# A change to a kernel

A Trainium2 kernel in Tile for eight cores. Each change is traced through the code before it is run; then its result is given, and at the end why.

## The reference

~~~python
import jax, jax.numpy as jnp
from jax import lax
import numpy as np
D_MODEL = 1024
BATCH = 1
SEQ = 2048
DEPTH = 1
MIX_W = D_MODEL
POOL_W = MIX_W // 2
POOL_GROUPS = 4
POOL_GC = POOL_W // POOL_GROUPS
POOL_WINDOWS = (2, 4, 8, 16)
RWKV_C = MIX_W - POOL_W
HEAD_N = 64
N_HEAD = RWKV_C // HEAD_N
DECAY_LORA = 64
ICLR_LORA = 64
GATE_LORA = 128
SHIFT_COLS = 3 * RWKV_C + DECAY_LORA + ICLR_LORA + GATE_LORA
IN_COLS = POOL_W + SHIFT_COLS
D_FF = ((8 * D_MODEL // 3 + 255) // 256) * 256
RMS_EPS = 1e-6
GN_EPS = 64e-5
kernel_name = "hybrid_pool_rwkv7_adaln_block"
def _rmsnorm(x, g):
    xf = x.astype(jnp.float32)
    y = xf * lax.rsqrt(jnp.mean(xf * xf, axis=-1, keepdims=True) + RMS_EPS)
    return (y * g.astype(jnp.float32)).astype(x.dtype)
def _modulate(h, shift, scale):
    return h * (1.0 + scale[:, None, :]) + shift[:, None, :]
def _token_shift(z):
    return jnp.pad(z, ((0, 0), (1, 0), (0, 0)))[:, :-1]
def _pool_mixer(u, pool_w, pool_scale):
    B, T, _ = u.shape
    uf = u.astype(jnp.float32).reshape(B, T, POOL_GROUPS, POOL_GC)
    cs = jnp.cumsum(uf, axis=1)
    t = jnp.arange(T)
    pooled = []
    for gi, w in enumerate(POOL_WINDOWS):
        csg = cs[:, :, gi]
        prev = jnp.pad(csg, ((0, 0), (w, 0), (0, 0)))[:, :T]
        cnt = jnp.minimum(t + 1, w).astype(jnp.float32)[None, :, None]
        pooled.append((csg - prev) / cnt)
    d = (jnp.stack(pooled, axis=2) - uf).astype(u.dtype)
    y = jnp.einsum('btgc,gcd->btgd', d, pool_w).reshape(B, T, POOL_W)
    return y * pool_scale
def _rwkv7_step(S, inp):
    r, w, k, v, a_vec, b_vec = inp
    sa = jnp.einsum('bhij,bhj->bhi', S, a_vec)
    S = S * w[:, :, None, :] + sa[..., None] * b_vec[:, :, None, :] + v[..., None] * k[:, :, None, :]
    y = jnp.einsum('bhij,bhj->bhi', S, r)
    return S, y
def _rwkv7_mixer(z, w0, w_decay_up, a0, w_iclr_up, w_gate_up, k_k, k_a, r_k, lnx_w, lnx_b):
    B, T, _ = z.shape
    f32 = jnp.float32
    cuts = np.cumsum([RWKV_C, RWKV_C, RWKV_C, DECAY_LORA, ICLR_LORA])
    r, k, v, xw, xa, xg = jnp.split(z, [int(i) for i in cuts], axis=-1)
    w_log = -jax.nn.softplus(-(w0 + jnp.tanh(xw) @ w_decay_up)) - 0.5
    decay = jnp.exp(-jnp.exp(w_log.astype(f32)))
    a = jax.nn.sigmoid(a0 + xa @ w_iclr_up)
    g = jax.nn.sigmoid(xg) @ w_gate_up
    heads = lambda t_: t_.astype(f32).reshape(B, T, N_HEAD, HEAD_N)
    kk = heads(k * k_k)
    kk = kk / jnp.maximum(jnp.sqrt(jnp.sum(kk * kk, axis=-1, keepdims=True)), 1e-12)
    k = k * (1.0 + (a - 1.0) * k_a)
    rh, kh, vh, wh, ah = heads(r), heads(k), heads(v), heads(decay), heads(a)
    tm = lambda t_: jnp.moveaxis(t_, 1, 0)
    S0 = jnp.zeros((B, N_HEAD, HEAD_N, HEAD_N), f32)
    _, y = lax.scan(_rwkv7_step, S0, (tm(rh), tm(wh), tm(kh), tm(vh), tm(-kk), tm(kk * ah)))
    y = jnp.moveaxis(y, 0, 1)
    mu = jnp.mean(y, axis=-1, keepdims=True)
    var = jnp.mean(jnp.square(y - mu), axis=-1, keepdims=True)
    yn = ((y - mu) * lax.rsqrt(var + GN_EPS)).reshape(B, T, RWKV_C) * lnx_w + lnx_b
    bonus = jnp.sum(rh * kh * r_k.astype(f32).reshape(N_HEAD, HEAD_N), axis=-1, keepdims=True) * vh
    out = (yn + bonus.reshape(B, T, RWKV_C)) * g
    return out.astype(z.dtype)
def setup_float32(seed: int = 0) -> dict:
    key = jax.random.key(0)
    ks = iter(jax.random.split(key, 32))
    f32 = jnp.float32
    nrm = lambda shape, s: jax.random.normal(next(ks), shape, f32) * s
    uni = lambda shape, lo, hi: jax.random.uniform(next(ks), shape, f32, lo, hi)
    L, D, C = DEPTH, D_MODEL, RWKV_C
    return {
        "x": nrm((BATCH, SEQ, D), 1.0),
        "c": nrm((BATCH, D), 1.0),
        "ada_w": nrm((L, D, 6 * D), D ** -0.5),
        "ada_b": nrm((L, 6 * D), 0.02),
        "norm1_g": 1.0 + nrm((L, D), 0.02),
        "w_in": nrm((L, D, IN_COLS), D ** -0.5),
        "mu_shift": uni((L, SHIFT_COLS), 0.05, 0.95),
        "pool_w": nrm((L, POOL_GROUPS, POOL_GC, POOL_GC), POOL_GC ** -0.5),
        "pool_scale": 1.0 + nrm((L, POOL_W), 0.1),
        "w0": uni((L, C), -6.0, -1.0),
        "w_decay_up": nrm((L, DECAY_LORA, C), 0.5 * DECAY_LORA ** -0.5),
        "a0": nrm((L, C), 0.1),
        "w_iclr_up": nrm((L, ICLR_LORA, C), 0.5 * ICLR_LORA ** -0.5),
        "w_gate_up": nrm((L, GATE_LORA, C), GATE_LORA ** -0.5),
        "k_k": 0.85 + nrm((L, C), 0.02),
        "k_a": 1.0 + nrm((L, C), 0.02),
        "r_k": nrm((L, C), 0.1),
        "lnx_w": 1.0 + nrm((L, C), 0.02),
        "lnx_b": nrm((L, C), 0.02),
        "w_out": nrm((L, MIX_W, D), MIX_W ** -0.5),
        "norm2_g": 1.0 + nrm((L, D), 0.02),
        "w_ffn_gu": nrm((L, D, 2 * D_FF), D ** -0.5),
        "w_ffn_down": nrm((L, D_FF, D), D_FF ** -0.5),
        "final_g": 1.0 + nrm((D,), 0.02),
    }
def reference_float32(x, c, ada_w, ada_b, norm1_g, w_in, mu_shift, pool_w, pool_scale, w0, w_decay_up, a0,
              w_iclr_up, w_gate_up, k_k, k_a, r_k, lnx_w, lnx_b, w_out, norm2_g, w_ffn_gu,
              w_ffn_down, final_g):
    c_act = jax.nn.silu(c)
    for i in range(DEPTH):
        mod = c_act @ ada_w[i] + ada_b[i]
        sh1, sc1, g1, sh2, sc2, g2 = jnp.split(mod, 6, axis=-1)
        h = _modulate(_rmsnorm(x, norm1_g[i]), sh1, sc1)
        z = h @ w_in[i]
        u_pool = z[..., :POOL_W]
        zr = z[..., POOL_W:]
        zr = zr + (_token_shift(zr) - zr) * mu_shift[i]
        y_pool = _pool_mixer(u_pool, pool_w[i], pool_scale[i])
        y_rwkv = _rwkv7_mixer(zr, w0[i], w_decay_up[i], a0[i], w_iclr_up[i], w_gate_up[i],
                              k_k[i], k_a[i], r_k[i], lnx_w[i], lnx_b[i])
        mix = jnp.concatenate([y_pool, y_rwkv], axis=-1) @ w_out[i]
        x = x + g1[:, None, :] * mix
        h2 = _modulate(_rmsnorm(x, norm2_g[i]), sh2, sc2)
        gate, up = jnp.split(h2 @ w_ffn_gu[i], 2, axis=-1)
        x = x + g2[:, None, :] * ((jax.nn.silu(gate) * up) @ w_ffn_down[i])
    return _rmsnorm(x, final_g)
_drawn_inputs = setup_float32
def setup_float32(seed=0):
    import zlib
    import numpy as np
    out = dict(_drawn_inputs(seed))
    spreads = {}
    factors = {'norm1_g': 4.846,
     'w_decay_up': 10.176,
     'a0': 5.698,
     'k_a': 3.525,
     'lnx_w': 200.0,
     'lnx_b': 200.0,
     'norm2_g': 20.513,
     'final_g': 24.374,
     'pool_scale': 6.029,
     'k_k': 64.0}
    for name, (base, spread) in spreads.items():
        noise = np.random.default_rng([zlib.crc32(name.encode()), seed]).standard_normal(out[name].shape)
        drawn = base * np.exp(spread * noise) if base else spread * noise
        out[name] = __import__('jax').numpy.asarray(drawn.astype(out[name].dtype))
    for name, factor in factors.items():
        out[name] = (out[name] * factor).astype(out[name].dtype)
    return out
def setup_inputs():
    return {k: jnp.asarray(v).astype(jnp.bfloat16) for k, v in setup_float32(0).items()}
def reference(**inputs):
    out = reference_float32(**{k: v.astype(jnp.float32) for k, v in inputs.items()})
    return jax.tree.map(lambda v: v.astype(jnp.bfloat16), out)
~~~

## The kernel

This version passes the check below.

~~~python
import ml_dtypes
import numpy as np
import concourse.bass as bass
import concourse.tile as tile
from concourse import mybir
from concourse.libnrt import PhysicalAddress, get_dma_mask_from_physical, logical_to_physical_core_id
BF = mybir.dt.bfloat16
F32 = mybir.dt.float32
AF = mybir.ActivationFunctionType
ALU = mybir.AluOpType
NCORE = 8
GROUPS = [list(range(NCORE))]
D = 1024
KD = 8
T = 2048
NT = T // NCORE
HALO = 16
NX = NT + HALO
POOL_W = 512
RC = 512
NP = 4
NCH = NT // 64
NU = NP * NCH
FF = 2816
NF = FF // 128
FA = 2
FB = 16
WINDOWS = (2, 4, 8, 16)
LAM = float(np.exp(-0.5))
RMS_EPS = 1e-6
GN_EPS = 64e-5
def input_shard_spec():
    return {}
def _bf(a):
    return np.ascontiguousarray(np.asarray(a, np.float32).astype(ml_dtypes.bfloat16))
def _constants():
    ident = np.eye(128)
    blk = np.kron(np.eye(2), np.ones((64, 64)))
    ones = np.ones((128, 128))
    ci = np.concatenate([np.eye(64) - 1.0 / 64] * 2, axis=0)
    r = np.arange(64)
    strict = (r[:, None] < r[None, :]).astype(np.float32)
    incl = (r[:, None] <= r[None, :]).astype(np.float32)
    low = (r[:, None] > r[None, :]).astype(np.float32)
    m = np.concatenate([-0.5 * strict, -0.5 * incl, strict, incl, -0.5 * low], axis=1)
    mask = np.concatenate([m, m], axis=0)
    reset = np.ones((128, NT))
    reset[:, ::64] = 0.0
    eye2 = np.concatenate([np.eye(64)] * 2, axis=0)
    sel = np.kron(np.eye(2), np.ones((64, 1)))
    return _bf(np.concatenate([ident, ones, ci, mask, reset, eye2, sel, blk], axis=1))
def _percore():
    tab = np.zeros((NCORE, 80), np.float32)
    for c in range(NCORE):
        tab[c, 0] = 1.0 if c > 0 else 0.0
        for q in range(7):
            tab[c, 1 + q] = 1.0 if q < c else 0.0
            tab[c, 65 + q] = 0.0 if q < c else 1.0
    return tab
def _poolfix():
    tab = np.zeros((NCORE, 64), np.float32)
    for c in range(NCORE):
        for g, w in enumerate(WINDOWS):
            for t in range(16):
                tab[c, g * 16 + t] = 1.0 / min(c * NT + t + 1, w)
    return tab
def kernel(tc, ins, outs):
    nc = tc.nc
    out = outs[0]
    pid = nc.partition_id()
    V, S, P, G, Q = nc.vector, nc.scalar, nc.tensor, nc.gpsimd, nc.sync
    cst_np = _constants()
    NCST = cst_np.shape[1]
    cst_d = nc.inline_tensor(cst_np, name="cst")
    core_d = nc.inline_tensor(_percore(), name="pcore")
    pfix_d = nc.inline_tensor(_poolfix(), name="pfix")
    x = ins["x"][0]
    ada_w = ins["ada_w"][0]
    w_in = ins["w_in"][0]
    from contextlib import ExitStack
    ctx = ExitStack()
    with ctx:
        cp = ctx.enter_context(tc.sbuf_pool(name="cp", bufs=1))
        ps = ctx.enter_context(tc.psum_pool(name="ps", bufs=1))
        gup = ExitStack()
        wgp = gup.enter_context(tc.sbuf_pool(name="wgp", bufs=1, side="right"))
        def psum(tag, shape, dt=F32):
            return ps.tile(shape, dt, name=tag, tag=tag, bufs={"a": 3, "b": 5}[tag])
        def ct(shape, dt, name):
            return cp.tile(shape, dt, name=name)
        cst = ct([128, NCST], BF, "cst")
        off = [0]
        def cut(n):
            off[0] += n
            return cst[:, off[0] - n:off[0]]
        ident, ones, ci, mask, reset, eye2, sel, blk = cut(128), cut(128), cut(64), cut(320), cut(NT), cut(64), cut(2), cut(128)
        pcore = ct([128, 80], F32, "pcore")
        pfix = ct([128, 64], F32, "pfix")
        par = ct([128, 80], F32, "par")
        xT = ct([128, KD, NT], BF, "xT")
        mixT = ct([128, KD, NT], BF, "mixT")
        gm1 = ct([128, 8], F32, "gm1")
        sh1 = ct([128, 8], F32, "sh1")
        m2 = ct([128, NCORE, 4], F32, "m2")
        m2s = ct([128, 4], F32, "m2s")
        two = ct([1, 1], BF, "two")
        g2b = ct([128, D], BF, "g2b")
        gm2 = ct([128, 8], F32, "gm2")
        mh = ct([128, 1], F32, "mh")
        w_out = wgp.tile([128, KD, D], BF, name="w_out")
        guA = wgp.tile([128, KD, 2, FA * 128], BF, name="guA")
        zctx = ExitStack()
        zp = zctx.enter_context(tc.sbuf_pool(name="zp", bufs=1))
        def zt(shape, dt, name, bufs=1):
            return zp.tile(shape, dt, name=name, tag=name, bufs=bufs)
        zwctx = ExitStack()
        zwp = zwctx.enter_context(tc.sbuf_pool(name="zw", bufs=1, side="right"))
        def zw(shape, dt, name, bufs=1):
            return zwp.tile(shape, dt, name=name, tag=name, bufs=bufs)
        win = zw([128, KD, POOL_W + 3 * RC + 256], BF, "win")
        sxctx = ExitStack()
        sxp = sxctx.enter_context(tc.sbuf_pool(name="sx", bufs=1, side="right"))
        def sx(shape, dt, name, bufs=1):
            return sxp.tile(shape, dt, name=name, tag=name, bufs=bufs)
        LC = POOL_W + 3 * RC
        xr = sx([128, 2, D], BF, "xr")
        xh = sx([HALO, D], BF, "xh")
        ada = sx([128, KD, 6, 128], BF, "ada")
        stc = sx([8, 128], BF, "stc")
        stg = sx([128, 128], BF, "stg")
        adab = sx([1, 6, 128], BF, "adab")
        adar = ada_w.rearrange("(k p) n -> p k n", p=128)
        winr = w_in.rearrange("(k p) n -> p k n", p=128)
        hb = ((pid + 7) % 8) * NT + (NT - HALO)
        S.dma_start(out=stc[:], in_=ins["c"].rearrange("a (n p) -> (a n) p", p=128))
        S.dma_start(out=cst[:, 0:128], in_=cst_d[:, 0:128])
        for j in (0, 1):
            Q.dma_start(out=ada[:, :, j, :], in_=adar[:, :, bass.ds(pid * 128 + j * D, 128)])
        Q.dma_start(out=xh[:], in_=x[bass.ds(hb, HALO), :])
        Q.dma_start(out=xr[:], in_=x[bass.ds(pid * NT, NT), :].rearrange("(b p) d -> p b d", p=128))
        G.dma_start(out=adab[:], in_=ins["ada_b"].rearrange("a (j n) -> a j n", j=6)[:, :, bass.ds(pid * 128, 128)])
        G.dma_start(out=pcore[:], in_=core_d[bass.ds(pid, 1), :].broadcast_to([128, 80]))
        Q.dma_start(out=cst[:, 128:], in_=cst_d[:, 128:])
        cact = zt([128, 8], BF, "cact")
        cth = zt([128, 8], F32, "cth")
        ptc = psum("b", [128, 8], BF)
        P.transpose(ptc[:], stc[:], ident[0:8, 0:8])
        S.activation(cth[:], ptc[:], AF.Tanh, scale=0.5)
        V.scalar_tensor_tensor(cact[:], cth[:], 1.0, ptc[:], ALU.add, ALU.mult)
        row = 0
        prow = {}
        for i, (nm, n) in enumerate((("norm1_g", 8), ("mu_shift", 14), ("w0", 4), ("a0", 4), ("k_k", 4), ("k_a", 4), ("r_k", 4),
                                     ("norm2_g", 8), ("pool_scale", 4), ("lnx_w", 4), ("lnx_b", 4))):
            prow[nm] = row
            (S if i % 2 else Q).dma_start(out=stg[row:row + n, :], in_=ins[nm].rearrange("a (n p) -> (a n) p", p=128))
            row += n
        npar = row
        wdec = zt([128, 2, RC], BF, "wdec")
        wgt = zt([128, RC], BF, "wgt")
        pw = zt([128, 4, 128], BF, "pw")
        V.memset(wdec[64:128, 0, :], 0.0)
        V.memset(wdec[0:64, 1, :], 0.0)
        G.dma_start(out=wdec[0:64, 0, :], in_=ins["w_decay_up"][0])
        G.dma_start(out=wdec[64:128, 1, :], in_=ins["w_iclr_up"][0])
        G.dma_start(out=wgt[:], in_=ins["w_gate_up"][0])
        G.dma_start(out=pfix[:], in_=pfix_d[bass.ds(pid, 1), :].broadcast_to([128, 64]))
        G.dma_start(out=pw[:], in_=ins["pool_w"][0].rearrange("g c d -> c g d"))
        Q.dma_start(out=win[:, :, LC:LC + 256], in_=winr[:, :, LC:LC + 256])
        for c0 in (2 * RC, RC, 3 * RC):
            Q.dma_start(out=win[:, :, c0:c0 + RC], in_=winr[:, :, c0:c0 + RC])
        for j in range(2, 6):
            Q.dma_start(out=ada[:, :, j, :], in_=adar[:, :, bass.ds(pid * 128 + j * D, 128)])
        Q.dma_start(out=win[:, :, 0:POOL_W], in_=winr[:, :, 0:POOL_W])
        gur = ins["w_ffn_gu"][0].rearrange("(k p) (o n) -> p k o n", p=128, o=2)
        def load_gu(dst, f0, f1):
            b = 0 if f0 < FA else FA if f0 < FB else FB
            for o in range(2):
                Q.dma_start(out=dst[:, :, o, (f0 - b) * 128:(f1 - b) * 128], in_=gur[:, :, o, f0 * 128:f1 * 128])
        Q.dma_start(out=w_out[:], in_=ins["w_out"][0].rearrange("(k p) n -> p k n", p=128))
        load_gu(guA, 0, FA)
        def evac(dst, src):
            nc.any.tensor_copy(dst, src)
        V.memset(mh[:], -0.5)
        V.memset(two[:], 2.0)
        def mod_local(j0, n, snd):
            pm = psum("b", [128, 8])
            for j in range(n):
                for k in range(KD):
                    P.matmul(pm[:, j:j + 1], lhsT=ada[:, k, j0 + j, :], rhs=cact[:, k:k + 1], start=(k == 0), stop=False)
                P.matmul(pm[:, j:j + 1], lhsT=adab[:, j0 + j, :], rhs=two[:], start=False, stop=True)
            V.tensor_scalar(snd, pm[:, 0:n], 0.5, None, ALU.mult)
        m1s = sx([128, 2], F32, "m1s")
        m1 = sx([128, NCORE, 2], F32, "m1")
        mod_local(0, 2, m1s[:])
        sq = sx([128, D], BF, "sq", 2)
        sqb = sx([128, D], BF, "sq", 2)
        sst = sx([128, 4], F32, "sst")
        V.memset(sst[:, 2:3], 1.0)
        V.memset(sst[:, 3:4], 1.0)
        S.activation(sq[0:HALO], xh[:], AF.Square, accum_out=sst[0:HALO, 2:3])
        S.activation(sq[:], xr[:, 0], AF.Square, accum_out=sst[:, 0:1])
        V.tensor_tensor_reduce(sqb[:], xr[:, 1], xr[:, 1], 1.0, 0.0, ALU.mult, ALU.add, sst[:, 1:2])
        V.tensor_scalar(sst[:, 0:3], sst[:, 0:3], 1.0 / D, RMS_EPS, ALU.mult, ALU.add)
        with tc.collective(replica_groups=GROUPS, shared_outs=[m1[:]], sems=1) as cc:
            inc = cc.remote_dma_broadcast_einops(m1[:], m1s[:], remote_sem=cc.sems[0], repeat="R p f -> S p R f")
            cc.wait_inc(cc.sems[0], inc, acquire=[m1[:]])
        G.tensor_tensor(sst[:, 0:3], sst[:, 0:3], mh[:].broadcast_to([128, 3]), ALU.pow)
        for kk in range(0, KD, 2):
            pt = psum("b", [128, 2, NT], BF)
            for k in (kk, kk + 1):
                for b in range(2):
                    P.transpose(pt[:, k - kk, b * 128:b * 128 + 128], xr[:, b, k * 128:k * 128 + 128], ident)
            evac(xT[:, kk:kk + 2, :], pt[:])
        ptp = psum("b", [128, 128], BF)
        P.transpose(ptp[:, 0:npar], stg[0:npar, :], ident[0:npar, 0:npar])
        V.tensor_copy(par[:, 0:npar], ptp[:, 0:npar])
        def prm(nm, i):
            return par[:, prow[nm] + i:prow[nm] + i + 1]
        def prms(nm, n=4):
            return par[:, prow[nm]:prow[nm] + n]
        omm = ct([128, 14], F32, "omm")
        V.tensor_scalar(omm[:], prms("mu_shift", 14), -1.0, 1.0, ALU.mult, ALU.add)
        hw = ct([128, 2, 4], F32, "hw")
        V.tensor_scalar(hw[:, 0], prms("w0"), 0.5, None, ALU.mult)
        V.tensor_scalar(hw[:, 1], prms("a0"), 0.5, None, ALU.mult)
        hka = ct([128, 4], F32, "hka")
        oka = ct([128, 4], F32, "oka")
        V.tensor_scalar(hka[:], prms("k_a"), 0.5, None, ALU.mult)
        V.tensor_scalar(oka[:], prms("k_a"), -0.5, 1.0, ALU.mult, ALU.add)
        V.tensor_copy(sh1[:], m1[:, :, 0])
        V.scalar_tensor_tensor(gm1, m1[:, :, 1], 1.0, prms("norm1_g", 8), ALU.add, ALU.mult)
        dgr = sx([128, 3, 128], BF, "dgr")
        S.activation(dgr[:, 1], ident, AF.Copy, scale=sst[:, 1:2])
        for i in (2, 0):
            V.tensor_scalar(dgr[:, i], ident, sst[:, i:i + 1], None, ALU.mult)
        hT = zt([128, KD, NX], BF, "hT")
        for k in range(KD):
            px = psum("ab"[k % 2], [128, 512])
            P.matmul(px[:, 0:HALO], lhsT=xh[:, k * 128:k * 128 + 128], rhs=dgr[0:HALO, 2, 0:HALO], start=True, stop=True)
            for b in range(2):
                P.matmul(px[:, HALO + b * 128:HALO + b * 128 + 128], lhsT=xr[:, b, k * 128:k * 128 + 128], rhs=dgr[:, b], start=True, stop=True)
            if k % 2:
                S.activation(hT[:, k, :], px[:, 0:NX], AF.Identity, scale=gm1[:, k:k + 1], bias=sh1[:, k:k + 1])
            else:
                V.tensor_scalar(hT[:, k, :], px[:, 0:NX], gm1[:, k:k + 1], sh1[:, k:k + 1], ALU.mult, ALU.add)
        for k in (0, 4):
            V.tensor_scalar(hT[:, k:k + 4, 0:HALO], hT[:, k:k + 4, 0:HALO], pcore[:, 0:1], None, ALU.mult)
        def zcols(c0):
            pz = psum("a", [128, 512])
            for k in range(KD):
                P.matmul(pz[:, 0:NT + 1], lhsT=win[:, k, c0:c0 + 128], rhs=hT[:, k, HALO - 1:NX], start=(k == 0), stop=(k == KD - 1))
            return pz
        def shifted(c0, dst):
            i = (c0 - POOL_W) // 128
            pz = zcols(c0)
            t = zt([128, NT], F32, "zs", 2)
            S.activation(t[:], pz[:, 0:NT], AF.Copy, scale=prm("mu_shift", i))
            V.scalar_tensor_tensor(dst, pz[:, 1:NT + 1], omm[:, i:i + 1], t[:], ALU.mult, ALU.add)
        l1 = zt([128, NT], BF, "l1")
        l2 = zt([128, NT], BF, "l2")
        shifted(LC, l1[:])
        S.activation(l1[0:64, :], l1[0:64, :], AF.Tanh)
        H2 = (slice(0, 64), slice(64, 128))
        snd = zt([128, NP, 128], BF, "snd")
        QY, XG, GT, GW, GB = ([None] * NP for _ in range(5))
        late = []
        def ch(ap):
            return ap.rearrange("p (c t) -> p c t", t=64)
        def bc(ap, n=64):
            return ap.unsqueeze(2).broadcast_to([128, ap.shape[1], n])
        kTs, aTs, css, rnbs = [], [], [], []
        for q in range(NP):
            kT = zt([128, NT], BF, f"kT{q}")
            shifted(POOL_W + RC + q * 128, kT[:])
            ksq = zt([128, NT], BF, "ksq", 2)
            S.activation(ksq[:], kT[:], AF.Square, scale=prm("k_k", q))
            pu = psum("b", [128, 512])
            P.matmul(pu[:, 0:NT], lhsT=wdec[:, 0, q * 128:q * 128 + 128], rhs=l1[:], start=True, stop=True)
            P.matmul(pu[:, NT:2 * NT], lhsT=wdec[:, 1, q * 128:q * 128 + 128], rhs=l1[:], start=True, stop=True)
            sg = zt([128, NT], F32, "sg", 2)
            aT = zt([128, NT], BF, f"aT{q}")
            S.activation(sg[:], pu[:, 0:NT], AF.Tanh, bias=hw[:, 0, q:q + 1], scale=0.5)
            S.activation(aT[:], pu[:, NT:2 * NT], AF.Tanh, bias=hw[:, 1, q:q + 1], scale=0.5)
            G.tensor_scalar(sg[:], sg[:], 1.0, None, ALU.add)
            pk = psum("b", [128, 2, 2])
            for b in range(2):
                P.matmul(pk[:, b, :], lhsT=ksq[:, b * 128:b * 128 + 128], rhs=sel, start=True, stop=True)
            rn = zt([128, 2, 2], F32, "rn", 2)
            rnb = zt([128, 2, 2], BF, f"rnb{q}")
            V.tensor_scalar(rn[:], pk[:], 1e-24, None, ALU.max)
            G.tensor_tensor(rnb[:], rn[:], mh[:].unsqueeze(2).broadcast_to([128, 2, 2]), ALU.pow)
            rnbs.append(rnb)
            cs = zt([128, NT], F32, f"cs{q}")
            V.tensor_tensor_scan(cs[:], reset, sg[:], 0.0, ALU.mult, ALU.add)
            kTs.append(kT)
            aTs.append(aT)
            css.append(cs)
        mod_local(2, 4, m2s[:])
        sxctx.close()
        exctx = ExitStack()
        exp_ = exctx.enter_context(tc.sbuf_pool(name="ex", bufs=1, side="right"))
        def ex(shape, dt, name, bufs=1):
            return exp_.tile(shape, dt, name=name, tag=name, bufs=bufs)
        def spread(pr, t):
            for b in range(2):
                for i, h in enumerate(H2):
                    P.matmul(pr[h, b * 128:b * 128 + 128], lhsT=t[:, b, i:i + 1].broadcast_to([128, 64]), rhs=ident, start=True, stop=True)
        def pair(q):
            rT = zt([128, NT], BF, "rT", 4)
            vT = zt([128, NT], BF, "vT", 4)
            kT, aT, cs = kTs[q], aTs[q], css[q]
            shifted(POOL_W + q * 128, rT[:])
            csv = ch(cs[:])
            Ep = zt([128, NCH, 66], BF, "Ep", 2)
            Em = zt([128, NT], BF, "Em", 2)
            lamc = zt([128, NCH], F32, "lamc", 2)
            lamn = zt([128, NCH], F32, "lamn", 2)
            G.memset(Ep[:, :, 0:2], 1.0)
            S.activation(Ep[:, :, 2:66], csv, AF.Exp, scale=-0.5 * LAM)
            S.activation(Em[:], cs[:], AF.Exp, scale=0.5 * LAM)
            S.activation(lamc[:], csv[:, :, 63], AF.Exp, scale=-0.5 * LAM)
            kp = zt([128, NT], BF, "kp", 4)
            V.tensor_scalar(kp[:], aT[:], hka[:, q:q + 1], oka[:, q:q + 1], ALU.mult, ALU.add)
            V.tensor_tensor(kp[:], kp[:], kT[:], ALU.mult)
            yield
            shifted(POOL_W + 2 * RC + q * 128, vT[:])
            kkn = zt([128, NT], BF, "kkn", 2)
            pr = psum("b", [128, 512])
            spread(pr, rnbs[q])
            V.scalar_tensor_tensor(kkn[:], kT[:], prm("k_k", q), pr[:, 0:NT], ALU.mult, ALU.mult)
            AR = zt([128, NCH, 128], BF, "AR", 4)
            Bt = zt([128, NT], BF, "Bt", 4)
            Kt = zt([128, NT], BF, "Kt", 4)
            Bh = zt([128, NT], BF, "Bh", 4)
            Kh = zt([128, NT], BF, "Kh", 4)
            V.tensor_tensor(AR[:, :, 0:64], ch(kkn[:]), Ep[:, :, 1:65], ALU.mult)
            V.scalar_tensor_tensor(Bt[:], aT[:], 1.0, kkn[:], ALU.add, ALU.mult)
            V.tensor_tensor(Bt[:], Bt[:], Em[:], ALU.mult)
            V.tensor_tensor(Kt[:], kp[:], Em[:], ALU.mult)
            V.tensor_tensor(AR[:, :, 64:128], ch(rT[:]), Ep[:, :, 2:66], ALU.mult)
            G.tensor_scalar(lamn[:], lamc[:], -0.5, None, ALU.mult)
            G.tensor_tensor(ch(Bh[:]), ch(Bt[:]), bc(lamn[:]), ALU.mult)
            G.tensor_tensor(ch(Kh[:]), ch(Kt[:]), bc(lamc[:]), ALU.mult)
            dg = zt([128, NCH, 64], BF, "dg", 4)
            G.tensor_tensor(dg[:], eye2.unsqueeze(1).broadcast_to([128, NCH, 64]), bc(lamc[:]), ALU.mult)
            yield
            W = ex([128, NCH, 320], BF, "W", 4)
            tk = ex([128, NCH, 320], BF, "tk", 4)
            N = zt([128, NCH, 192], BF, "N", 8)
            for c in range(NCH):
                cl = slice(c * 64, c * 64 + 64)
                pw_ = psum("b", [128, 512])
                for lo, hi, A, B in ((0, 128, Bt[:, cl], AR[:, c, :]), (128, 256, Kt[:, cl], AR[:, c, :]), (256, 320, AR[:, c, 0:64], Bt[:, cl])):
                    for h in H2:
                        P.matmul(pw_[h, lo:hi], lhsT=A[h], rhs=B[h], start=True, stop=True)
                V.tensor_tensor(W[:, c, :], pw_[:, 0:320], mask, ALU.mult)
            G.tensor_tensor(N[:, :, 64:128], W[:, :, 0:64], eye2.unsqueeze(1).broadcast_to([128, NCH, 64]), ALU.add)
            yield
            pn = [psum("b", [128, 512]) for _ in range(2)]
            for c in range(NCH):
                o = (c % 2) * 192
                for lo, A, B in ((0, 256, 0), (128, 0, 256)):
                    for h in H2:
                        P.matmul(pn[c // 2][h, o + lo:o + lo + 64], lhsT=W[h, c, A:A + 64], rhs=W[h, c, B:B + 64], start=True, stop=True)
            for g in range(2):
                pv = pn[g][:, 0:384].rearrange("p (c b i) -> p c b i", c=2, b=3)
                nv = N[:, 2 * g:2 * g + 2, :].rearrange("p c (b i) -> p c b i", b=3)
                evac(nv[:, :, 0:3:2, :], pv[:, :, 0:3:2, :])
            yield
            for g in range(2):
                pt = psum("b", [128, 512])
                for c in (2 * g, 2 * g + 1):
                    cl = slice(c * 64, c * 64 + 64)
                    o = (c % 2) * 256
                    for i, (A, B) in enumerate(((vT[:, cl], ci), (Bh[:, cl], eye2), (Kh[:, cl], eye2), (AR[:, c, 0:64], eye2))):
                        for h in H2:
                            P.matmul(pt[h, o + i * 64:o + i * 64 + 64], lhsT=A[h], rhs=B[h], start=True, stop=True)
                evac(tk[:, 2 * g:2 * g + 2, 0:256], pt[:].rearrange("p (c f) -> p c f", c=2))
            for it in range(5):
                last = it == 4
                N2 = zt([128, NCH, 192], BF, "N", 8)
                for g in range(2):
                    pn = psum("b", [128, 512])
                    for c in (2 * g, 2 * g + 1):
                        o = (c % 2) * 192
                        lo = 64 if last else 0
                        for h in H2:
                            P.matmul(pn[h, o + lo:o + 128], lhsT=N[h, c, 128:192], rhs=N[h, c, lo:128], start=True, stop=False)
                        for h in H2:
                            P.matmul(pn[h, o + 64:o + 128], lhsT=eye2[h], rhs=N[h, c, 64:128], start=False, stop=True)
                        if not last:
                            for h in H2:
                                P.matmul(pn[h, o + 128:o + 192], lhsT=N[h, c, 0:64], rhs=N[h, c, 128:192], start=True, stop=True)
                    pv = pn[:, 0:384].rearrange("p (c f) -> p c f", c=2)
                    sl = slice(64, 128) if last else slice(0, 192)
                    evac(N2[:, 2 * g:2 * g + 2, sl], pv[:, :, sl])
                N = N2
                if it == 1:
                    pm = psum("b", [128, 512])
                    for c in range(NCH):
                        for h in H2:
                            P.matmul(pm[h, c * 64:c * 64 + 64], lhsT=W[h, c, 128:192], rhs=tk[h, c, 0:64], start=True, stop=True)
                    evac(tk[:, :, 256:320], pm[:, 0:256].rearrange("p (c f) -> p c f", c=NCH))
                yield
            pu = psum("b", [128, NCH, 128])
            for c in range(NCH):
                for h in H2:
                    P.matmul(pu[h, c, :], lhsT=N[h, c, 64:128], rhs=tk[h, c, 192:320], start=True, stop=True)
            Ub = zt([128, NCH, 128], BF, "Ub", 4)
            evac(Ub[:], pu[:])
            yield
            X = zt([128, 7, 128], BF, f"XG{q}")
            p3 = psum("b", [128, NCH, 128])
            for c in range(NCH):
                s = (c + 3) % 4
                for h in H2:
                    if c == 0:
                        P.matmul(p3[h, s, 0:64], lhsT=tk[h, c, 64:128], rhs=Ub[h, c, 0:64], start=True, stop=False)
                    else:
                        P.matmul(p3[h, s, 0:64], lhsT=Ub[h, c, 0:64], rhs=tk[h, c, 64:128], start=True, stop=False)
                for h in H2:
                    P.matmul(p3[h, s, 0:64], lhsT=eye2[h], rhs=dg[h, c, :], start=False, stop=True)
                for h in H2:
                    P.matmul(p3[h, s, 64:128], lhsT=tk[h, c, 64:128], rhs=Ub[h, c, 64:128], start=True, stop=False)
                for h in H2:
                    P.matmul(p3[h, s, 64:128], lhsT=tk[h, c, 128:192], rhs=tk[h, c, 0:64], start=False, stop=True)
            evac(X[:, 0:4, :], p3[:])
            XG[q] = X
            yield
            for c in range(1, NCH):
                px = psum("b", [128, 512])
                for h in H2:
                    P.matmul(px[h, 0:128], lhsT=X[h, c - 1, 0:64], rhs=X[h, 2 + c, :], start=True, stop=False)
                for h in H2:
                    P.matmul(px[h, 64:128], lhsT=eye2[h], rhs=X[h, c - 1, 64:128], start=False, stop=True)
                evac(X[:, 3 + c, :], px[:, 0:128])
                yield
            pg = psum("b", [128, NCH, 64])
            for c in range(NCH):
                for h in H2:
                    P.matmul(pg[h, c, :], lhsT=X[h, 3 + c, 0:64], rhs=eye2[h], start=True, stop=True)
            gt = zt([128, 3, 64], BF, f"GT{q}")
            V.tensor_copy(snd[:, q, 0:64], pg[:, 3, :])
            G.tensor_copy(snd[:, q, 64:128], X[:, 6, 64:128])
            S.copy(gt[:], pg[:, 0:3, :])
            GT[q] = gt
            def outputs():
                p4 = psum("b", [128, NCH, 128])
                for c in range(NCH):
                    for h in H2:
                        P.matmul(p4[h, c, 0:64], lhsT=eye2[h], rhs=AR[h, c, 64:128], start=True, stop=False)
                    for h in H2:
                        P.matmul(p4[h, c, 0:64], lhsT=Ub[h, c, 0:64], rhs=W[h, c, 64:128], start=False, stop=True)
                    for h in H2:
                        P.matmul(p4[h, c, 64:128], lhsT=Ub[h, c, 64:128], rhs=W[h, c, 64:128], start=True, stop=False)
                    for h in H2:
                        P.matmul(p4[h, c, 64:128], lhsT=tk[h, c, 0:64], rhs=W[h, c, 192:256], start=False, stop=True)
                qy = zt([128, NCH, 128], BF, f"QY{q}")
                evac(qy[:], p4[:])
                QY[q] = qy
            def gates():
                pb = psum("b", [128, 512])
                rkk = zt([128, NT], BF, "rkk", 4)
                V.scalar_tensor_tensor(rkk[:], rT[:], prm("r_k", q), kp[:], ALU.mult, ALU.mult)
                P.matmul(pb[:, 0:NT], lhsT=wgt[:, q * 128:q * 128 + 128], rhs=l2[:], start=True, stop=True)
                P.matmul(pb[:, NT:2 * NT], lhsT=blk, rhs=rkk[:], start=True, stop=True)
                gw = zt([128, NT], BF, f"gw{q}")
                gb = zt([128, NT], BF, f"gb{q}")
                S.activation(gw[:], pb[:, 0:NT], AF.Copy, scale=prm("lnx_w", q))
                V.tensor_tensor(gb[:], pb[:, NT:2 * NT], vT[:], ALU.mult)
                V.scalar_tensor_tensor(gb[:], gb[:], prm("lnx_b", q), pb[:, 0:NT], ALU.add, ALU.mult)
                GW[q] = gw
                GB[q] = gb
            late.append((outputs, gates))
        def mixer():
            mb = zt([128, NP, NX], F32, "mb")
            for g, w in enumerate(WINDOWS):
                pz = psum("a", [128, 512])
                for k in range(KD):
                    P.matmul(pz[:, 0:NX], lhsT=win[:, k, g * 128:g * 128 + 128], rhs=hT[:, k, :], start=(k == 0), stop=(k == KD - 1))
                u = mb[:, g % 2]
                S.copy(u, pz[:, 0:NX])
                s = u
                n, m = 1, 0
                while n < w:
                    s2 = mb[:, 2 + m % 2]
                    m += 1
                    V.tensor_tensor(s2[:, 2 * n - 1:NX], s[:, 2 * n - 1:NX], s[:, n - 1:NX - n], ALU.add)
                    s = s2
                    n *= 2
                yield
                dT = zt([128, NT], BF, "dT", 2)
                hd = zt([128, HALO], F32, "phd", 2)
                V.tensor_tensor(hd[:], s[:, HALO:2 * HALO], pfix[:, g * 16:g * 16 + 16], ALU.mult)
                V.tensor_tensor(dT[:, 0:HALO], hd[:], u[:, HALO:2 * HALO], ALU.subtract)
                V.scalar_tensor_tensor(dT[:, HALO:], s[:, 2 * HALO:], 1.0 / w, u[:, 2 * HALO:], ALU.mult, ALU.subtract)
                py = psum("a", [128, 512])
                P.matmul(py[:, 0:NT], lhsT=pw[:, g, :], rhs=dT[:], start=True, stop=True)
                S.activation(mixT[:, g, :], py[:, 0:NT], AF.Copy, scale=prm("pool_scale", g))
                yield
        todo = [(0, pair(0)), (4, pair(1)), (8, pair(2)), (12, pair(3))]
        rnd = 0
        while todo:
            for item in list(todo):
                if item[0] <= rnd and next(item[1], item) is item:
                    todo.remove(item)
            rnd += 1
        gat = ex([128, NCORE, NP, 128], BF, "gat")
        with tc.collective(replica_groups=GROUPS, shared_outs=[gat[:], m2[:]], sems=2) as cc:
            i2 = cc.remote_dma_broadcast_einops(m2[:], m2s[:], remote_sem=cc.sems[1], repeat="R p f -> S p R f")
            inc = cc.remote_dma_broadcast_einops(gat[:], snd[:], remote_sem=cc.sems[0], repeat="R p a b -> S p R a b")
            cc.wait_inc(cc.sems[1], i2, acquire=[m2[:]])
            cc.wait_inc(cc.sems[0], inc, acquire=[gat[:]])
        shifted(LC + 128, l2[:])
        S.activation(l2[:], l2[:], AF.Tanh, scale=0.5)
        V.tensor_scalar(l2[:], l2[:], 0.5, 0.5, ALU.mult, ALU.add)
        for _ in mixer():
            pass
        for f in late[0]:
            f()
        V.scalar_tensor_tensor(gm2, m2[:, :, 2], 1.0, prms("norm2_g", 8), ALU.add, ALU.mult)
        St = [ex([128, 2, 64], BF, f"St{g}") for g in range(2)]
        for g in range(2):
            V.tensor_scalar(St[g][:], gat[:, 0, 2 * g:2 * g + 2, 64:128], pcore[:, 1:2], None, ALU.mult)
        fill = [f for w in late[1:] for f in w]
        for r in range(1, NCORE - 1):
            for g in range(2):
                pp = psum("b", [128, 2, 64])
                P.matmul(pp[:], lhsT=ident, rhs=gat[:, r, 2 * g:2 * g + 2, 64:128], start=True, stop=False)
                for q in range(2):
                    for h in H2:
                        P.matmul(pp[h, q, :], lhsT=gat[h, r, 2 * g + q, 0:64], rhs=St[g][h, q, :], start=False, stop=(q == 1))
                V.copy_predicated(St[g][:], pcore[:, 1 + r:2 + r].bitcast(mybir.dt.int32).unsqueeze(2).broadcast_to([128, 2, 64]), pp[:])
            fill.pop(0)()
        for hf in range(2):
            pg = psum("b", [128, 512])
            for d in range(4):
                dc = hf * 4 + d
                dgb = zt([128, 128], BF, "dgb", 2)
                G.tensor_scalar(dgb[:], ident, m2[:, dc, 3:4], None, ALU.mult)
                P.matmul(pg[:, d * 128:d * 128 + 128], lhsT=ones, rhs=dgb[:], start=True, stop=True)
            S.copy(g2b[:, hf * 512:hf * 512 + 512], pg[:])
        sc = ex([128, NP, 3, 64], BF, "sc")
        for g in range(2):
            pS = psum("b", [128, 2, 4, 64])
            for q in (2 * g, 2 * g + 1):
                P.matmul(pS[:, q % 2, 0:3, :], lhsT=ident, rhs=XG[q][:, 3:6, 64:128], start=True, stop=False)
                for c in range(3):
                    for h in H2:
                        P.matmul(pS[h, q % 2, c, :], lhsT=GT[q][h, c, :], rhs=St[g][h, q % 2, :], start=False, stop=(c == 2))
            evac(sc[:, 2 * g:2 * g + 2], pS[:, :, 0:3, :])
        pY, ygw = [], []
        ysq = ex([128, NP, NT], BF, "ysq")
        pv = psum("b", [128, 2, NP, 2])
        for g in range(2):
            py = psum("b", [128, 2, NT])
            for q in (2 * g, 2 * g + 1):
                P.matmul(py[:, q % 2, :], lhsT=ident, rhs=QY[q][:, :, 64:128], start=True, stop=False)
                for c in range(NCH):
                    for h in H2:
                        st = St[g][h, q % 2, :] if c == 0 else sc[h, q, c - 1, :]
                        P.matmul(py[h, q % 2, c * 64:c * 64 + 64], lhsT=st, rhs=QY[q][h, c, 0:64], start=False, stop=(c == NCH - 1))
            S.activation(ysq[:, 2 * g:2 * g + 2, :], py[:], AF.Square)
            for q in (2 * g, 2 * g + 1):
                yg = ex([128, NT], BF, f"yg{q}")
                V.tensor_tensor(yg[:], py[:, q % 2, :], GW[q][:], ALU.mult)
                ygw.append(yg)
                for b in range(2):
                    P.matmul(pv[:, b, q, :], lhsT=ysq[:, q, b * 128:b * 128 + 128], rhs=sel, start=True, stop=True)
        gv = ex([128, 16], F32, "gv")
        gh = ex([128, 16], F32, "gh")
        gy = [ex([128, 16], F32, f"gy{i}") for i in range(2)]
        gt_ = ex([128, 16], F32, "gt_")
        vr = ex([128, 2, NP, 2], BF, "vr")
        V.tensor_scalar(gv[:], pv[:].rearrange("p b q h -> p (b q h)"), 1.0 / 64, GN_EPS, ALU.mult, ALU.add)
        V.tensor_scalar(gy[0][:].bitcast(mybir.dt.int32), gv[:].bitcast(mybir.dt.int32), -0.5, 1597463007.0, ALU.mult, ALU.add)
        V.tensor_scalar(gh[:], gv[:], -0.5, None, ALU.mult)
        for i in range(2):
            y = gy[i % 2][:]
            V.tensor_tensor(gt_[:], y, y, ALU.mult)
            V.tensor_tensor(gt_[:], gt_[:], gh[:], ALU.mult)
            V.scalar_tensor_tensor(vr[:].rearrange("p b q h -> p (b q h)") if i == 1 else gy[1 - i % 2][:], gt_[:], 1.5, y, ALU.add, ALU.mult)
        for q in range(NP):
            pr = psum("b", [128, 512])
            spread(pr, vr[:, :, q, :])
            t = ex([128, NT], BF, "ytmp", 2)
            V.tensor_tensor(t[:], pr[:, 0:NT], ygw[q][:], ALU.mult)
            (G if q % 2 else V).tensor_tensor(mixT[:, 4 + q, :], t[:], GB[q][:], ALU.add)
        exctx.close()
        zwctx.close()
        zctx.close()
        wop = gup.enter_context(tc.sbuf_pool(name="wo", bufs=1, side="right"))
        guB = wop.tile([128, KD, 2, (FB - FA) * 128], BF, name="guB")
        load_gu(guB, FA, 10)
        load_gu(guB, 10, FB)
        bctx = ExitStack()
        bp = bctx.enter_context(tc.sbuf_pool(name="bp", bufs=1))
        def bt(shape, dt, name, bufs=1):
            return bp.tile(shape, dt, name=name, tag=name, bufs=bufs)
        guC = bt([128, KD, 2, (NF - FB) * 128], BF, "guC")
        load_gu(guC, FB, NF)
        def gu(k, o, f):
            t, f0 = (guA, 0) if f < FA else (guB, FA) if f < FB else (guC, FB)
            return t[:, k, o, (f - f0) * 128:(f - f0) * 128 + 128]
        w_dn = bt([128, NF, D], BF, "w_dn")
        dnr = ins["w_ffn_down"][0].rearrange("(k p) n -> p k n", p=128)
        for f0, f1 in ((0, 6), (6, 12), (12, 17), (17, 22)):
            Q.dma_start(out=w_dn[:, f0:f1, :], in_=dnr[:, f0:f1, :])
        fgb = bt([128, D], BF, "fgb")
        Q.dma_start(out=fgb[:], in_=ins["final_g"].rearrange("(a n) -> a n", a=1).broadcast_to([128, D]))
        x1T = bt([128, KD, NT], BF, "x1T")
        h2T = bt([128, KD, NT], BF, "h2T")
        sq2 = bt([128, KD, NT], BF, "sq2")
        pss = [psum("a", [128, 8]) for _ in range(2)]
        for dc in range(KD):
            po = psum("b", [128, 512])
            for k in range(KD):
                P.matmul(po[:, 0:NT], lhsT=w_out[:, k, dc * 128:dc * 128 + 128], rhs=mixT[:, k, :], start=(k == 0), stop=(k == KD - 1))
            V.scalar_tensor_tensor(x1T[:, dc, :], po[:, 0:NT], m2[:, dc, 0:1], xT[:, dc, :], ALU.mult, ALU.add)
            S.activation(sq2[:, dc, :], x1T[:, dc, :], AF.Square)
        for b in range(2):
            for k in range(KD):
                P.matmul(pss[b][:, 0:1], lhsT=sq2[:, k, b * 128:b * 128 + 128], rhs=ones[:, 0:1], start=(k == 0), stop=(k == KD - 1))
        ms2 = bt([128, 2], F32, "ms2")
        rsb = bt([128, 2], BF, "rsb")
        rs2 = bt([128, NT], BF, "rs2")
        for b in range(2):
            V.tensor_scalar(ms2[:, b:b + 1], pss[b][:, 0:1], 1.0 / D, RMS_EPS, ALU.mult, ALU.add)
        G.tensor_tensor(rsb[:], ms2[:], mh[:].broadcast_to([128, 2]), ALU.pow)
        pr = psum("b", [128, 512])
        for b in range(2):
            P.matmul(pr[:, b * 128:b * 128 + 128], lhsT=rsb[:, b:b + 1].broadcast_to([128, 128]), rhs=ident, start=True, stop=True)
        V.tensor_copy(rs2[:], pr[:, 0:NT])
        xn2 = bt([128, KD, NT], BF, "xn2")
        for k in range(KD):
            V.tensor_tensor(xn2[:, k, :], x1T[:, k, :], rs2[:], ALU.mult)
            if k % 2:
                S.activation(h2T[:, k, :], xn2[:, k, :], AF.Identity, scale=gm2[:, k:k + 1], bias=m2[:, k, 1:2])
            else:
                V.tensor_scalar(h2T[:, k, :], xn2[:, k, :], gm2[:, k:k + 1], m2[:, k, 1:2], ALU.mult, ALU.add)
        act = bt([128, NF, NT], BF, "act")
        for f in range(NF):
            pf = psum("a", [128, 512])
            for k in range(KD):
                P.matmul(pf[:, 0:NT], lhsT=gu(k, 0, f), rhs=h2T[:, k, :], start=(k == 0), stop=(k == KD - 1))
            for k in range(KD):
                P.matmul(pf[:, NT:2 * NT], lhsT=gu(k, 1, f), rhs=h2T[:, k, :], start=(k == 0), stop=(k == KD - 1))
            sg = bt([128, NT], BF, "sg", 2)
            S.activation(sg[:], pf[:, 0:NT], AF.Silu)
            V.tensor_tensor(act[:, f, :], sg[:], pf[:, NT:2 * NT], ALU.mult)
            V.tensor_tensor(w_dn[:, f, :], w_dn[:, f, :], g2b[:], ALU.mult)
        gup.close()
        ob = bt([128, 2, D], BF, "ob")
        with tc.sbuf_pool(name="fin", bufs=1, side="right") as fp:
            ov = out[0].rearrange("(r b p) d -> b p r d", b=2, p=128)
            for b in range(2):
                fin = fp.tile([128, NCORE - 1, D], BF, name=f"fin{b}")
                ssf = bt([128, 4], F32, "ssf", 2)
                pys = []
                for n in range(2):
                    py = psum("b", [128, 512])
                    pys.append(py)
                    for f in range(NF):
                        P.matmul(py[:], lhsT=act[:, f, b * 128:b * 128 + 128], rhs=w_dn[:, f, n * 512:n * 512 + 512], start=(f == 0), stop=False)
                    for d in range(4):
                        dc = n * 4 + d
                        P.matmul(py[:, d * 128:d * 128 + 128], lhsT=x1T[:, dc, b * 128:b * 128 + 128], rhs=ident, start=False, stop=(d == 3))
                    junk = bt([128, 512], F32, "junk", 2)
                    S.activation(junk[:], py[:], AF.Square, accum_out=ssf[:, n:n + 1])
                V.tensor_tensor(ssf[:, 2:3], ssf[:, 0:1], ssf[:, 1:2], ALU.add)
                V.tensor_scalar(ssf[:, 2:3], ssf[:, 2:3], 1.0 / D, RMS_EPS, ALU.mult, ALU.add)
                G.tensor_tensor(ssf[:, 3:4], ssf[:, 2:3], mh[:, 0:1], ALU.pow)
                for n in range(2):
                    V.scalar_tensor_tensor(ob[:, b, n * 512:n * 512 + 512], pys[n][:], ssf[:, 3:4], fgb[:, n * 512:n * 512 + 512], ALU.mult, ALU.mult)
                with tc.collective(replica_groups=GROUPS, shared_outs=[fin[:]], sems=2, stream=f"out{b}") as cc:
                    for arm in tc.SwitchCoreId([mybir.EngineType.Pool, mybir.EngineType.SP], n=128):
                        rank = arm.logical % NCORE
                        first = arm.logical - rank
                        def phys(r):
                            return logical_to_physical_core_id(first + r, arm.node_id_4)
                        def mask(r):
                            return get_dma_mask_from_physical(phys(r), phys(0))
                        def near(r):
                            return int(mask(r).bit_count() == 16)
                        if rank:
                            to = PhysicalAddress.from_phys(phys(0), node_id=arm.node_id_4)
                            cc.remote_dma(fin[:, rank - 1, :], ob[:, b, :], remote_sem=cc.sems[near(rank)], pid=to.pnc, routing_id=to.rid, dma_engine_mask=mask(rank))
                        else:
                            cc.wait_entry_barrier(synchronizes=[fin[:]])
                            Q.dma_start(out=ov[b, :, 0], in_=ob[:, b, :])
                            for side in (1, 0):
                                rs = [r for r in range(1, NCORE) if near(r) == side]
                                cc.wait_inc(cc.sems[side], sum(mask(r).bit_count() for r in rs), acquire=[fin[:, r - 1, :] for r in rs])
                                for r in rs:
                                    Q.dma_start(out=ov[b, :, r], in_=fin[:, r - 1, :])
        bctx.close()
~~~

## The check

Each version is built for the chip and then run in the instruction-level simulator with its race detector on. The run must end, and the outputs must be finite and agree with the reference within bounds. A version can fail by a data race, a semaphore race, a deadlock, NaN or inf, wrong values, a read of memory that it has not written, or a refusal by the build. The simulator fills memory that was never written with NaN and refuses most reads of bytes that still belong to an earlier tile. Tile gives a tile its slot at its first write; tiles of one tag take their slots in the order in which the code first writes them, while other ready work may be reordered; a deadlock over slots is found when the kernel is built.

## Change 1, to the kernel above

~~~diff
--- before.py
+++ after.py
@@ -102,7 +102,6 @@
         gm1 = ct([128, 8], F32, "gm1")
         sh1 = ct([128, 8], F32, "sh1")
         m2 = ct([128, NCORE, 4], F32, "m2")
-        m2s = ct([128, 4], F32, "m2s")
         two = ct([1, 1], BF, "two")
         g2b = ct([128, D], BF, "g2b")
         gm2 = ct([128, 8], F32, "gm2")
@@ -211,6 +210,10 @@
                 for b in range(2):
                     P.transpose(pt[:, k - kk, b * 128:b * 128 + 128], xr[:, b, k * 128:k * 128 + 128], ident)
             evac(xT[:, kk:kk + 2, :], pt[:])
+        dgr = sx([128, 3, 128], BF, "dgr")
+        S.activation(dgr[:, 1], ident, AF.Copy, scale=sst[:, 1:2])
+        for i in (2, 0):
+            V.tensor_scalar(dgr[:, i], ident, sst[:, i:i + 1], None, ALU.mult)
         ptp = psum("b", [128, 128], BF)
         P.transpose(ptp[:, 0:npar], stg[0:npar, :], ident[0:npar, 0:npar])
         V.tensor_copy(par[:, 0:npar], ptp[:, 0:npar])
@@ -218,21 +221,8 @@
             return par[:, prow[nm] + i:prow[nm] + i + 1]
         def prms(nm, n=4):
             return par[:, prow[nm]:prow[nm] + n]
-        omm = ct([128, 14], F32, "omm")
-        V.tensor_scalar(omm[:], prms("mu_shift", 14), -1.0, 1.0, ALU.mult, ALU.add)
-        hw = ct([128, 2, 4], F32, "hw")
-        V.tensor_scalar(hw[:, 0], prms("w0"), 0.5, None, ALU.mult)
-        V.tensor_scalar(hw[:, 1], prms("a0"), 0.5, None, ALU.mult)
-        hka = ct([128, 4], F32, "hka")
-        oka = ct([128, 4], F32, "oka")
-        V.tensor_scalar(hka[:], prms("k_a"), 0.5, None, ALU.mult)
-        V.tensor_scalar(oka[:], prms("k_a"), -0.5, 1.0, ALU.mult, ALU.add)
         V.tensor_copy(sh1[:], m1[:, :, 0])
         V.scalar_tensor_tensor(gm1, m1[:, :, 1], 1.0, prms("norm1_g", 8), ALU.add, ALU.mult)
-        dgr = sx([128, 3, 128], BF, "dgr")
-        S.activation(dgr[:, 1], ident, AF.Copy, scale=sst[:, 1:2])
-        for i in (2, 0):
-            V.tensor_scalar(dgr[:, i], ident, sst[:, i:i + 1], None, ALU.mult)
         hT = zt([128, KD, NX], BF, "hT")
         for k in range(KD):
             px = psum("ab"[k % 2], [128, 512])
@@ -245,6 +235,15 @@
                 V.tensor_scalar(hT[:, k, :], px[:, 0:NX], gm1[:, k:k + 1], sh1[:, k:k + 1], ALU.mult, ALU.add)
         for k in (0, 4):
             V.tensor_scalar(hT[:, k:k + 4, 0:HALO], hT[:, k:k + 4, 0:HALO], pcore[:, 0:1], None, ALU.mult)
+        omm = ct([128, 14], F32, "omm")
+        V.tensor_scalar(omm[:], prms("mu_shift", 14), -1.0, 1.0, ALU.mult, ALU.add)
+        hw = ct([128, 2, 4], F32, "hw")
+        V.tensor_scalar(hw[:, 0], prms("w0"), 0.5, None, ALU.mult)
+        V.tensor_scalar(hw[:, 1], prms("a0"), 0.5, None, ALU.mult)
+        hka = ct([128, 4], F32, "hka")
+        oka = ct([128, 4], F32, "oka")
+        V.tensor_scalar(hka[:], prms("k_a"), 0.5, None, ALU.mult)
+        V.tensor_scalar(oka[:], prms("k_a"), -0.5, 1.0, ALU.mult, ALU.add)
         def zcols(c0):
             pz = psum("a", [128, 512])
             for k in range(KD):
@@ -261,7 +260,7 @@
         shifted(LC, l1[:])
         S.activation(l1[0:64, :], l1[0:64, :], AF.Tanh)
         H2 = (slice(0, 64), slice(64, 128))
-        snd = zt([128, NP, 128], BF, "snd")
+        snd = zt([128, NP * 128 + 8], BF, "snd")
         QY, XG, GT, GW, GB = ([None] * NP for _ in range(5))
         late = []
         def ch(ap):
@@ -295,7 +294,10 @@
             kTs.append(kT)
             aTs.append(aT)
             css.append(cs)
+        m2s = ct([128, 4], F32, "m2s")
         mod_local(2, 4, m2s[:])
+        V.tensor_copy(snd[:, NP * 128:NP * 128 + 4], m2s[:])
+        V.tensor_tensor(snd[:, NP * 128 + 4:], m2s[:], snd[:, NP * 128:NP * 128 + 4], ALU.subtract)
         sxctx.close()
         exctx = ExitStack()
         exp_ = exctx.enter_context(tc.sbuf_pool(name="ex", bufs=1, side="right"))
@@ -440,8 +442,8 @@
                 for h in H2:
                     P.matmul(pg[h, c, :], lhsT=X[h, 3 + c, 0:64], rhs=eye2[h], start=True, stop=True)
             gt = zt([128, 3, 64], BF, f"GT{q}")
-            V.tensor_copy(snd[:, q, 0:64], pg[:, 3, :])
-            G.tensor_copy(snd[:, q, 64:128], X[:, 6, 64:128])
+            V.tensor_copy(snd[:, q * 128:q * 128 + 64], pg[:, 3, :])
+            G.tensor_copy(snd[:, q * 128 + 64:q * 128 + 128], X[:, 6, 64:128])
             S.copy(gt[:], pg[:, 0:3, :])
             GT[q] = gt
             def outputs():
@@ -505,12 +507,11 @@
                 if item[0] <= rnd and next(item[1], item) is item:
                     todo.remove(item)
             rnd += 1
-        gat = ex([128, NCORE, NP, 128], BF, "gat")
-        with tc.collective(replica_groups=GROUPS, shared_outs=[gat[:], m2[:]], sems=2) as cc:
-            i2 = cc.remote_dma_broadcast_einops(m2[:], m2s[:], remote_sem=cc.sems[1], repeat="R p f -> S p R f")
-            inc = cc.remote_dma_broadcast_einops(gat[:], snd[:], remote_sem=cc.sems[0], repeat="R p a b -> S p R a b")
-            cc.wait_inc(cc.sems[1], i2, acquire=[m2[:]])
+        gat = ex([128, NCORE, NP * 128 + 8], BF, "gat")
+        with tc.collective(replica_groups=GROUPS, shared_outs=[gat[:]], sems=1) as cc:
+            inc = cc.remote_dma_broadcast_einops(gat[:], snd[:], remote_sem=cc.sems[0], repeat="R p f -> S p R f")
             cc.wait_inc(cc.sems[0], inc, acquire=[gat[:]])
+        gv4 = gat[:, :, 0:NP * 128].rearrange("p r (q f) -> p r q f", q=NP)
         shifted(LC + 128, l2[:])
         S.activation(l2[:], l2[:], AF.Tanh, scale=0.5)
         V.tensor_scalar(l2[:], l2[:], 0.5, 0.5, ALU.mult, ALU.add)
@@ -518,18 +519,19 @@
             pass
         for f in late[0]:
             f()
+        V.tensor_tensor(m2[:], gat[:, :, NP * 128:NP * 128 + 4], gat[:, :, NP * 128 + 4:], ALU.add)
         V.scalar_tensor_tensor(gm2, m2[:, :, 2], 1.0, prms("norm2_g", 8), ALU.add, ALU.mult)
         St = [ex([128, 2, 64], BF, f"St{g}") for g in range(2)]
         for g in range(2):
-            V.tensor_scalar(St[g][:], gat[:, 0, 2 * g:2 * g + 2, 64:128], pcore[:, 1:2], None, ALU.mult)
+            V.tensor_scalar(St[g][:], gv4[:, 0, 2 * g:2 * g + 2, 64:128], pcore[:, 1:2], None, ALU.mult)
         fill = [f for w in late[1:] for f in w]
         for r in range(1, NCORE - 1):
             for g in range(2):
                 pp = psum("b", [128, 2, 64])
-                P.matmul(pp[:], lhsT=ident, rhs=gat[:, r, 2 * g:2 * g + 2, 64:128], start=True, stop=False)
+                P.matmul(pp[:], lhsT=ident, rhs=gv4[:, r, 2 * g:2 * g + 2, 64:128], start=True, stop=False)
                 for q in range(2):
                     for h in H2:
-                        P.matmul(pp[h, q, :], lhsT=gat[h, r, 2 * g + q, 0:64], rhs=St[g][h, q, :], start=False, stop=(q == 1))
+                        P.matmul(pp[h, q, :], lhsT=gv4[h, r, 2 * g + q, 0:64], rhs=St[g][h, q, :], start=False, stop=(q == 1))
                 V.copy_predicated(St[g][:], pcore[:, 1 + r:2 + r].bitcast(mybir.dt.int32).unsqueeze(2).broadcast_to([128, 2, 64]), pp[:])
             fill.pop(0)()
         for hf in range(2):
~~~

### Trace

1. The hunks in order.
 - `m2s` leaves its early place among the `cp` tiles.
 - The `dgr` tile (pool `sx`) and its three writes move above the `ptp` transpose.
 - `omm`, `hw`, `hka`, `oka` move below the `hT` loops, and the old `dgr` block goes.
 - `snd` becomes `[128, 520]` bf16, flat.
 - `m2s` is created just before `mod_local(2, 4, ...)`. Two Vector operations then write `snd[:, 512:516]` and `snd[:, 516:520]`.
 - The per-pair writes into `snd` use flat columns.
 - `gat` becomes `[128, 8, 520]`. The collective has one shared output, one semaphore, one broadcast and one wait. `gv4` is a view of columns 0:512.
 - `m2` is now written by a local Vector add. The other readers of `gat` go through `gv4`.

2. `dgr` earlier: are its inputs ready? It reads `ident` and `sst[:, 0:3]`. The last write of `sst` is `G.tensor_tensor(sst[:, 0:3], ..., ALU.pow)`, which precedes the new place in the code, so the dependency is tracked. Column 2 is all ones before `accum_out=sst[0:HALO, 2:3]` fills 16 rows, so every row is defined. The writes use no PSUM and do not depend on `ptp` or `m1`. Vector now meets `dgr` before the `par` copy. `pow` on GpSimd needs only `sst` and `mh`, and whatever GpSimd holds from the first collective needs `m1s`, issued earlier on Vector. No cycle arises.

3. `omm`, `hw`, `hka`, `oka` later: is any of them read first? The `hT` loop reads `gm1`, `sh1`, `dgr`, `xh`, `xr`; the halo lines read `pcore`. The first reader of `omm` is `shifted(LC, l1[:])`, of `hw` the four-trip `kT` loop, of `hka`/`oka` the body of `pair`. All come after the new lines, and `par` is filled before. Closed by that order.

4. `m2s` created late in `cp`: does a tile of an outer pool, created after `zp` is open, get a valid place? The pool `cp` is open until the end, and `omm = ct(...)` is likewise created after `zp`, `zw` and `sx` are open. Its first write is `V.tensor_scalar(snd, pm[:, 0:n], 0.5, None, ALU.mult)` inside `mod_local`, where the parameter `snd` is local to that function and names `m2s[:]`, not the global send tile. Columns 0 to 3 are all written (n = 4). `ada` slots 2 to 5 are loaded and `sx` closes only afterwards.

5. The split. `snd[:, 512:516]` receives bf16(m2s). The subtract then reads fp32 `m2s` and bf16 `snd[:, 512:516]` and writes `snd[:, 516:520]`. The output range is disjoint from the input range. Both inputs are in SBUF and start at partition 0, so the quadrant rule of the Trainium skill's Vector page is met. That page also warns that a same-engine read after write needs a wait; the read is of tile `snd`, a traced dependency, so a wait is generated. The subtraction is elementwise and accumulates nothing. The residual of a bf16 rounding, itself rounded to bf16, leaves about 2^-17 relative error, so the rebuilt `m2` is nearly fp32.

6. Is every column of `snd` written before it is sent? For q = 0 the pair writes 0:64 and 64:128; q = 1 writes 128:256; q = 3 writes 384:512. With 256:384 of q = 2, and 512:516 and 516:520, that makes 520 columns. The send names the whole of `snd`, so it waits for all of these writers. GpSimd copies from `X` in SBUF, never PSUM; Vector copies the PSUM part. No other instruction writes `snd` afterwards.

7. The broadcast. `repeat="R p f -> S p R f"` takes `[128, 520]` to `[128, 8, 520]`, the same form as `m1s` `[128, 2]` to `m1` `[128, 8, 2]`. Sender c fills `gat[:, c, :]`, bytes c·1040 to c·1040+1039 of each partition: core 0 has 0..1039, core 7 has 7280..8319, and 8320 bytes is the tile's row. The slots are disjoint.

8. Removed semaphore. The old `cc.sems[1]`, `i2` and its wait covered `m2` alone. Both the send into `m2` and `acquire=[m2[:]]` go with it, so no increment or wait is left without a partner. The remaining wait uses the `inc` returned by its own call on `cc.sems[0]`, with `acquire=[gat[:]]`. The tail travels inside the same `gat` transfer, and the Trainium skill's DMA page says that the full count means that all data has landed. The mean of a partial count does not arise.

9. Does the remote write to `gat` hit bytes that a slower core still uses? `gat` sits in `ex`, over the place freed by `sx`. It is still declared in `shared_outs`, and the collective keeps its default entry handling for it; only its row grows.

10. `m2` as a local tile. The only writer is `V.tensor_tensor(m2[:], gat[:, :, 512:516], gat[:, :, 516:], ALU.add)`: shapes `[128, 8, 4]` on all three, fp32 output. It follows the acquire of `gat`. First reader: `gm2` on the next line; then `m2[:, dc, 3:4]` for `g2b`, `m2[:, dc, 0:1]` for `x1T`, `m2[:, k, 1:2]` for `h2T`. All lie later. Index r still carries model columns r·128.., as each core's `mod_local` used its own `pid * 128` slice.

11. `gv4` indexing. The view has strides r = 520, q = 128, f = 1. For r = 1, g = 0: elements 520 + {0, 128} + 64..127, the H halves of core 1. For r = 6, g = 1, q = 1: 3120 + 384 + 0..63, the G part of pair 3. Both stay clear of the tail (row offset 512). `gv4[h, ...]` slices dim 0 into partitions 0–63 and 64–127, with lhsT and rhs on the same halves. The name differs from `gv`. No direct four-index read of `gat` is left in the printed code.

12. Space. `gat` grows by 128 bytes and `snd` by 16; `cp` keeps the same tiles. A rough sum of `cp`, `wgp`, `zw`, `zp` and `ex` gives about 200,000 bytes per partition against about 212,992 usable, so the growth fits. PSUM tags and counts do not change.

13. Weighing. Nothing found survives. The riskiest new access is the read of `gat[:, :, 512:520]` that builds `m2` from other cores' data; `cc.wait_inc(cc.sems[0], inc, acquire=[gat[:]])` closes it, with the tail written ahead of the send. The forecast is that the version builds, ends and agrees with the reference.

Verdict before the run: it passes the check (chance of passing: 90 in 100).

### Result

The version passed the check.

## Why change 1 passed

A near version produced NaN or inf:

~~~text
concourse.bass_interp.WorkerFailure: Worker process crashed during simulation: 6 (exit code 1), 7 (exit code 1)
Worker 6 raised bass_rust.NonfiniteError: snd_328 has 3 nan elements, 0.004507211538461539%
(The other workers' errors are in this exception's `raised`, and on stderr.)
~~~

From that version to this one:

~~~diff
--- before.py
+++ after.py
@@ -295,5 +295,8 @@
             aTs.append(aT)
             css.append(cs)
-        mod_local(2, 4, snd[:, NP * 128:].bitcast(F32))
+        m2s = ct([128, 4], F32, "m2s")
+        mod_local(2, 4, m2s[:])
+        V.tensor_copy(snd[:, NP * 128:NP * 128 + 4], m2s[:])
+        V.tensor_tensor(snd[:, NP * 128 + 4:], m2s[:], snd[:, NP * 128:NP * 128 + 4], ALU.subtract)
         sxctx.close()
         exctx = ExitStack()
@@ -517,5 +520,5 @@
         for f in late[0]:
             f()
-        V.tensor_copy(m2[:], gat[:, :, NP * 128:].bitcast(F32))
+        V.tensor_tensor(m2[:], gat[:, :, NP * 128:NP * 128 + 4], gat[:, :, NP * 128 + 4:], ALU.add)
         V.scalar_tensor_tensor(gm2, m2[:, :, 2], 1.0, prms("norm2_g", 8), ALU.add, ALU.mult)
         St = [ex([128, 2, 64], BF, f"St{g}") for g in range(2)]
~~~

The place most likely to break is the tail of `snd`, which now carries the modulation inside a bf16 tile. The near version wrote raw fp32 bits there: `mod_local(2, 4, snd[:, NP * 128:].bitcast(F32))`. Four fp32 values fill eight bf16 columns, and the broadcast `cc.remote_dma_broadcast_einops(gat[:], snd[:], ...)` names `snd` as bf16. Half of those columns hold the low 16 bits of a float, and some such patterns decode as bf16 NaN. The message fits: `snd_328 has 3 nan elements, 0.004507211538461539%`; 3 of 128 × 520 = 66,560 elements is that percentage. The message gives no index, but the two versions differ only in how the tail is written and read back, and the version with bf16 numbers in the tail ran without NaN.

The passing version stores only real bf16 numbers: `V.tensor_copy(snd[:, NP * 128:NP * 128 + 4], m2s[:])` and the residual from the `ALU.subtract` line. The receiver adds both halves in `V.tensor_tensor(m2[:], ..., ALU.add)`. That the simulator checked the elements of this send as bf16 comes from the message, not from a skill page.

The merged wait also holds: `acquire=[gat[:]]` covers the whole buffer, tail included, so the local add that builds `m2` waits for the count. The wait itself holds no engine; this core's later accesses of `gat` wait for the count.

On a chip. No chip run of this version is shown, and a pass in the simulator leaves that open.

The trace in hindsight. The forecast was right. Steps 5, 6 and 10 decided it: both tail halves are proper bf16 values, all 520 columns are written before the send, and `m2` is rebuilt after the acquire. The trace did not ask whether the tail's bit patterns are finite as bf16, the point on which the near version failed; its arithmetic in step 5 covers it indirectly.

Step 9 leaned on "default entry handling", which the printed lines do not show; the pass settles that doubt for the simulator. Step 12's "about 200,000 bytes" is a stated estimate without a sum; the successful build settles the fit.

Recounted and sound: 1040 bytes per rank, 8320 per row, offsets 3120 + 384, growth of 128 and 16 bytes.

To carry over. When fp32 values are merged into a bf16 message, check that every bf16 element sent is a finite number as bf16; a bitcast payload can decode as NaN, while a high part plus residual does not.
